# A change to a kernel

A Trainium2 kernel in Tile. Each change is traced through the code before it is run; then its result is given, and at the end why.

## The inputs

From the reference program:

~~~python
D_MODEL = 2048
BATCH = 1
SEQ = 256
DEPTH = 1
CHUNK = 64
D_BRANCH = D_MODEL // 2
HEAD_DIM = 64
RWKV_HEADS = D_BRANCH // HEAD_DIM
ATTN_HEADS = D_BRANCH // HEAD_DIM
LORA_DECAY = 64
LORA_ICLR = 64
DECAY_SCALE = 0.606531
PAST_CHUNKS = 8
PAST = PAST_CHUNKS * CHUNK
BAND = (PAST_CHUNKS + 1) * CHUNK
REL_CLIP = 256
N_BRANCH = 2
NORM_EPS = 1e-6
GN_EPS = 64e-5
IN_SIZES = (D_BRANCH,) * 8 + (D_MODEL,) * 2
D_IN = sum(IN_SIZES)
kernel_name = "hybrid_rwkv7_chunkattn_gated_block"
_first_inputs = setup_inputs
_narrow_inputs = setup_inputs
~~~

The reference program's inputs, by name, type and shape:

~~~text
x: float32 [1, 256, 2048]
pre_norm_g: float32 [1, 2048]
post_norm_g: float32 [1, 2048]
w_in: float32 [1, 2048, 12288]
mu_rkv: float32 [1, 3, 1024]
mu_wa: float32 [1, 2, 2048]
w0: float32 [1, 1024]
w1: float32 [1, 2048, 64]
w2: float32 [1, 64, 1024]
a0: float32 [1, 1024]
a1: float32 [1, 2048, 64]
a2: float32 [1, 64, 1024]
k_k: float32 [1, 1024]
k_a: float32 [1, 1024]
r_k: float32 [1, 16, 64]
ln_x_g: float32 [1, 1024]
ln_x_b: float32 [1, 1024]
rel_bias: float32 [1, 16, 513]
w_branch_rwkv: float32 [1, 1024, 2048]
w_branch_attn: float32 [1, 1024, 2048]
b_merge: float32 [1, 2, 2048]
w_out: float32 [1, 2048, 2048]
~~~

## The kernel

This version passes the check below. Parts that the changes do not touch are left out, as marked.

~~~python
from collections import deque
from contextlib import ExitStack
import concourse.bass as bass
import concourse.tile as tile
from concourse import mybir
from concourse.masks import make_identity
from concourse._compat import with_exitstack
F32 = mybir.dt.float32
F32R = mybir.dt.float32r
AF = mybir.ActivationFunctionType
ALU = mybir.AluOpType
AX = mybir.AxisListType
PSUM = bass.MemoryType.PSUM
DRAM = bass.MemoryType.DRAM
QF = 2
QB = 2
BQ = 2
BD = 1
NR = 3
NH = 4
NL = 4
ZI = 6
NWARM = 11
FIRST = ((0, 1), (1, 1), (2, 2))
ORDER = "q0 r2 v0 z0 v1 r6 r0 z2 q2 q4 q6 z4 r4 z6"
P = 128
D = 2048
DB = 1024
T = 256
C = 64
KT = D // P
KB = DB // P
DECAY = 0.606531
NORM_EPS = 1e-6
GN_EPS = 64e-5
V_PRE, V_MUW, V_MUA = 0, 16, 32
V_MUR, V_MUK, V_MUV = 48, 56, 64
V_A0, V_KK, V_KA, V_RK, V_LG, V_LB = 72, 80, 88, 96, 104, 112
NV = 120
H_A0, H_KA = 0, 8
O_R, O_K, O_V, O_ZR, O_Q, O_KA, O_VA, O_ZA, O_MR, O_MA = (
    0, 1024, 2048, 3072, 4096, 5120, 6144, 7168, 8192, 10240)
@with_exitstack
def kernel_body(ctx: ExitStack, tc, x, xt, vecs, w_in, wa1, w2, a2, w0, rel, w_br, w_ba, w_out, post_g, bm, out):
    nc = tc.nc
    PE, ACT, DVE, POOL = nc.tensor, nc.scalar, nc.vector, nc.gpsimd
    cp = ctx.enter_context(tc.tile_pool(name="cp", bufs=1))
    st = ctx.enter_context(tc.tile_pool(name="st", bufs=3))
    bg = ctx.enter_context(tc.tile_pool(name="bg", bufs=1))
    tp = ctx.enter_context(tc.tile_pool(name="tp", bufs=2))
    pm = ctx.enter_context(tc.tile_pool(name="pm", bufs=2, space=PSUM))
    ps = ctx.enter_context(tc.tile_pool(name="ps", bufs=4, space=PSUM))
    dr = ctx.enter_context(tc.tile_pool(name="dr", bufs=2, space=DRAM))
    def small(name):
        return ps.tile([P, 512], F32, tag="sm", name=name)
    def col(t, o):
        return t[:, o:o + 1]
    ahead = {}
    def queue(ins, go=True):
        e = ins.ins.engine
        if go and e in ahead:
            tc.add_manual_dep(ins.ins, ahead[e].name, mybir.DependencyInfo(
                mybir.DependencyClass.NoSync, mybir.DependencyReason.DATA), reason="queue")
        if go:
            ahead[e] = ins.ins
    def split(h, l, src, go=False):
        queue(ACT.activation(h, src, AF.Copy), go)
        queue(DVE.tensor_tensor(l, src, h.bitcast(F32), op=ALU.subtract), go)
    def w_tile(nm):
        return st.tile([P, 4, 256], F32, tag="raw", name=f"raw_{nm}", bufs=NR)
    def w_load(src, k0, c0, nm):
        t = w_tile(nm)
        nc.sync.dma_start(t, src[k0 * P:(k0 + 4) * P, c0:c0 + 256].rearrange("(k p) c -> p k c", p=P))
        return t
    def wide_chunks(src, c0, nm):
        def load(g):
            t = w_tile(f"{nm}{g}")
            nc.sync.dma_start(t.rearrange("p k c -> p (k c)").rearrange("p (k c) -> p k c", k=2),
                              src[g * 256:(g + 1) * 256, c0:c0 + 512].rearrange("(k p) c -> p k c", p=P))
            return t
        return [lambda g=g: load(g) for g in range(src.shape[0] // 256)]
    def chunks(src, ktiles, c0, nm):
        return [lambda g=g: w_load(src, g * 4, c0, f"{nm}{g}") for g in range(ktiles // 4)]
    vt = cp.tile([P, NV], F32, name="vt")
    nc.scalar.dma_start(vt, vecs)
    raw8 = bg.tile([P, 8, 4, 256], F32, tag="hth", name="raw8")
    hn = []
    hr = [bg.tile([P, n, 2, T], F32R, tag=t, name=f"hr_{t}") for t, n in (("A", 8), ("yrl", 4), ("yrh", 4))]
    xT = [bg.tile([P, 8, T], F32, tag=t, name=f"xT_{t}") for t in ("UV", "R")]
    xs2 = bg.tile([P, 4, T], F32, tag="bon", name="xs2")
    warm = cp.tile([P, 2], F32, name="warm")
    DVE.memset(warm, 1.0)
    ACT.activation(warm[:, 0:1], warm[:, 1:2], AF.Sqrt)
    wo = tp.tile([P, P], F32, tag="kk", name="wo")
# ... lines 95 to 98 left out
    def h_raw(k):
        t = hr[0][:, k] if k < 8 else hr[1 + (k - 8) // 4][:, k % 4]
        return t[:, 0, :], t[:, 1, :]
    def h_norm(k):
        return hn[0][:, k]
    def first_raw(g):
        def f(wh, wl):
            xg = xT[g // 2][:, (g % 2) * 4:(g % 2) * 4 + 4, :]
            raw = raw8[:, 2 * g]
            for k, n in FIRST if g == 0 else ((0, 4),):
                rows = slice((4 * g + k) * P, (4 * g + k + n) * P)
                queue(nc.sync.dma_start(xg[:, k:k + n, :], xt[rows, :].rearrange("(k p) t -> p k t", p=P)))
                queue((nc.sync if g else nc.scalar).dma_start(raw[:, k:k + n, :], w_in[rows, O_K:O_K + 256].rearrange("(k p) c -> p k c", p=P)))
            for k, n in FIRST if g == 0 else ((0, 4),):
                for i in range(k, k + n):
                    kk = 4 * g + i
                    hk = h_raw(kk)
                    queue(ACT.activation(hk[0], xg[:, i, :], AF.Copy, scale=col(vt, V_PRE + kk)), not g)
                    queue(DVE.scalar_tensor_tensor(hk[1], xg[:, i, :], col(vt, V_PRE + kk), hk[0].bitcast(F32),
                                                   op0=ALU.mult, op1=ALU.subtract), not g)
                split(wh[:, k:k + n, :], wl[:, k:k + n, :], raw[:, k:k + n, :], not g)
        f.whole = True
        return f
    def second_raw(g):
        def f(wh, wl):
            raw = raw8[:, 2 * g + 1]
            queue(nc.sync.dma_start(raw, w_in[g * 512:(g + 1) * 512, O_R:O_R + 256].rearrange("(k p) c -> p k c", p=P)))
            split(wh, wl, raw, not g)
            xg = xT[g // 2][:, (g % 2) * 4:(g % 2) * 4 + 4, :]
            if g == 0:
                queue(ACT.activation(xs2, xg, AF.Square))
            else:
                sq = bg.tile([P, 4, T], F32, tag=("v", "s", "v")[g - 1], name=f"xsq{g}")
                ACT.activation(sq, xg, AF.Square)
                DVE.tensor_tensor(xs2, xs2, sq, op=ALU.add)
        f.whole = True
        return f
    ident = cp.tile([P, P], F32, name="ident")
    make_identity(nc, ident)
    rones = tp.tile([P, 2, T], F32, tag="zs", name="rones", bufs=1)
    ones = rones[:, 1, 0:P]
    POOL.memset(ones, 1.0)
    onesb = cp.tile([P, P], F32, name="onesb")
# ... lines 142 to 144 left out
    onesr = cp.tile([P, P], F32R, name="onesr")
    DVE.tensor_copy(onesr, onesb)
    cen = cp.tile([P, P], F32, name="cen")
    DVE.scalar_tensor_tensor(cen, onesb, -1.0 / 64.0, ident, op0=ALU.mult, op1=ALU.add)
    eps = cp.tile([P, 3], F32, name="eps")
# ... lines 150 to 152 left out
    cum = cp.tile([P, 2, 65], F32, name="cum")
# ... lines 154 to 160 left out
    msk = cp.tile([P, 2, C], F32, name="msk")
    mtmp = tp.tile([P, 2, C], F32, tag="ta", name="mtmp")
# ... lines 163 to 166 left out
    m16 = cp.tile([P, C], F32, name="m16")
    POOL.memset(m16, 0.0)
    mt2 = tp.tile([P, C], F32, tag="ta", name="mt2")
# ... lines 170 to 172 left out
            v = t[:, b:b + 16]
            POOL.memset(v, 1.0)
            POOL.affine_select(v, v, pattern=[[0, 16]], compare_op=ALU.is_ge, fill=0.0, base=-(o + b + 16), channel_multiplier=1)
            POOL.affine_select(v, v, pattern=[[0, 16]], compare_op=ALU.is_ge, fill=0.0, base=o + b + 31, channel_multiplier=-1)
    DVE.tensor_copy(m16[64:128], mt2[64:128])
    om = cp.tile([P, 24], F32, name="om")
    DVE.tensor_scalar(om, vt[:, V_MUR:V_MUR + 24], -1.0, 1.0, op0=ALU.mult, op1=ALU.add)
    hv = cp.tile([P, 16], F32, name="hv")
    for o, v in ((H_A0, V_A0), (H_KA, V_KA)):
        DVE.tensor_scalar_mul(hv[:, o:o + 8], vt[:, v:v + 8], 0.5)
    side, back = deque(), deque()
    def step(d, n):
        while n > 0 and d:
            try:
                next(d[0])
                n -= 1
            except StopIteration:
                d.popleft()
    def pump(n):
        nonlocal turn
        turn += 1
        step(side, n)
        if turn % BD == 0:
            step(back, BQ)
    def drain():
        step(side, 10 ** 9)
        step(back, 10 ** 9)
    turn = 0
    plan = []
    def product(nm, raws, act, token_major, done=None, quota=1, before=None, wide=False, first=False):
        plan.append(dict(nm=nm, raws=raws, act=act, tm=token_major, done=done, quota=quota, before=before, wide=wide, first=first))
    def project(nm, c0, done, token_major=False, quota=1, **kw):
        product(nm, chunks(w_in, KT, c0, nm), kw.pop("act", h_norm), token_major, done, quota, **kw)
    def matmuls(acc, q, m, kk, k, wh, wl, first, last):
        a = q["act"](kk)
        ms = slice(m * P, (m + 1) * P)
        o = acc[:, m, 0:256]
        pair = not isinstance(a, tuple)
        if q["wide"]:
            wh, wl = (t.rearrange("p k c -> p (k c)").rearrange("p (k c) -> p k c", k=2) for t in (wh, wl))
# ... lines 213 to 218 left out
        else:
            ops = ((o, wh[:, k, ms], a[0]), (o, wh[:, k, ms], a[1]), (o, wl[:, k, ms], a[0]))
        for n, (d, u, v) in enumerate(ops):
            PE.matmul(d, u, v, start=first and n == 0, stop=last and n == len(ops) - 1)
    def run_plan():
        steps = [(q, g) for g in range(4) for q in plan[:2]] + [(q, g) for q in plan[2:] for g in range(len(q["raws"]))]
        parts = {}
        def prepare(n):
            q, g = steps[n]
            if q is plan[-1] and g == len(q["raws"]) - 1:
                wh = bg.tile([P, 4, 256], F32R, tag="v", name="wh_last")
                wl = bg.tile([P, 4, 256], F32R, tag="bon", name="wl_last")
            else:
                wh, wl = (st.tile([P, 4, 256], F32R, tag=t, name=f"{t}_{q['nm']}{g}", bufs=n) for t, n in (("wh", NH), ("wl", NL)))
# ... lines 233 to 235 left out
            else:
                split(wh, wl, raw())
            parts[n] = (wh, wl)
        ready = 0
        for n, (q, g) in enumerate(steps):
            while ready < len(steps) and ready <= n + 2:
                prepare(ready)
                ready += 1
            if g == 0:
                if q["before"]:
                    q["before"]()
                if q["first"]:
                    q["acc"] = small(f"acc_{q['nm']}").rearrange("p (m t) -> p m t", m=2)
                else:
                    q["acc"] = pm.tile([P, 2, 512], F32, tag="mm", name=f"acc_{q['nm']}")
            acc = q["acc"]
            ng = len(q["raws"])
            if q is plan[-1]:
                if g == ng - 1:
                    for m in range(2):
                        o = acc if not m else small("acc_last").unsqueeze(1).to_broadcast([P, 2, 512])
                        for kk in range(4 * ng):
                            matmuls(o, q, m, kk, kk % 4, *parts[n - ng + 1 + kk // 4], kk == 0, kk == 4 * ng - 1)
                        q["done"](o, m)
            elif q["wide"]:
                for m in range(2):
                    for k in range(2):
                        kk = 2 * g + k
                        matmuls(acc, q, m, kk, k, *parts[n], kk == 0, kk == 2 * ng - 1)
            else:
                if isinstance(q["act"](0), tuple) or q["tm"]:
                    cuts = [range(k, k + i) for k, i in FIRST] if n == 0 else (range(4),)
                else:
                    cuts = ()
                    wh, wl = parts[n]
                    for low in range(2):
                        for m in range(2):
                            for k in range(4):
                                a = q["act"](4 * g + k)
                                ms = slice(m * P, (m + 1) * P)
                                if low:
                                    PE.matmul(acc[:, m, 0:256], wl[:, k, ms], a[:, 0, :], start=False, stop=g == ng - 1 and k == 3)
                                else:
                                    PE.matmul(acc[:, m, :], wh[:, k, ms], a.rearrange("p n t -> p (n t)"), start=g == 0 and k == 0, stop=False)
                for ks in cuts:
                    for m in range(2):
                        for k in ks:
                            kk = 4 * g + k
                            one = q["first"]
                            matmuls(acc, q, m, kk, k, *parts[n], kk == 0 and (m == 0 or not one), kk == 4 * ng - 1 and (m == 1 or not one))
            if q is not plan[-1]:
                pump(q["quota"])
                if g == ng - 1 and q["done"]:
                    q["done"](acc)
    rbc = rones[:, 0, :]
    rb2 = rbc.unsqueeze(1).to_broadcast([P, 2, T])
    def norm_factor():
        DVE.tensor_tensor(xs2[:, 0:2, :], xs2[:, 0:2, :], xs2[:, 2:4, :], op=ALU.add)
        DVE.tensor_tensor(xs2[:, 0, :], xs2[:, 0, :], xs2[:, 1, :], op=ALU.add)
        pb = small("rb")
        PE.matmul(pb[:, :T], ones, xs2[:, 0, :], start=True, stop=True)
        ACT.activation(rbc, pb[:, :T], AF.Sqrt, scale=1.0 / D, bias=eps[:, 0:1])
        DVE.reciprocal(rbc, rbc)
    def normalise():
        hn.append(bg.tile([P, KT, 2, T], F32R, tag="hth", name="hn"))
        for g in range(4):
            xg = xT[g // 2][:, (g % 2) * 4:(g % 2) * 4 + 4, :]
            hg = hn[0][:, 4 * g:4 * g + 4]
            for i in range(4):
                DVE.scalar_tensor_tensor(xg[:, i, :], xg[:, i, :], col(vt, V_PRE + 4 * g + i), rbc, op0=ALU.mult, op1=ALU.mult)
            split(hg[:, :, 0, :], hg[:, :, 1, :], xg)
            yield
        RA.append(bg.tile([P, 2 * DB], F32, tag="R", name="RA"))
        nc.sync.dma_start(RA[0][64:128, DB:2 * DB], a2)
        POOL.memset(RA[0][0:64, DB:2 * DB], 0.0)
    def take(out, acc, raw=False):
        if raw:
            DVE.tensor_tensor(out, acc[:, :, 0:256], rb2, op=ALU.mult)
        else:
            ACT.activation(out, acc[:, :, 256:512], AF.Copy)
            DVE.tensor_tensor(out, acc[:, :, 0:256], out, op=ALU.add)
    w2e = bg.tile([65, DB], F32, tag="w2", name="w2e")
    RA = []
    zw = cp.tile([65, T], F32, name="zw")
    za = cp.tile([P, T], F32, name="za")
# ... lines 321 to 323 left out
    def lora_weights(q):
        if not q:
            ab = bg.tile([P, 8, 256], F32, tag="AB1", name="lab0")
            lab.extend((ab[:, 0:4], ab[:, 4:8]))
        else:
            lab.extend(bg.tile([P, 4, 256], F32, tag=t, name=f"lab_{t}") for t in ("Y", "s"))
        for g in (2 * q, 2 * q + 1):
            queue(nc.sync.dma_start(lab[g][:, :, 0:128], wa1[g * 512:(g + 1) * 512, :].rearrange("(k p) c -> p k c", p=P)))
    def lora_raw(g):
        def f(wh, wl):
            ab = lab[g]
            for n, o in ((0, V_MUW), (1, V_MUA)):
                mu = vt[:, o + 4 * g:o + 4 * g + 4].unsqueeze(2).to_broadcast([P, 4, 64])
                DVE.tensor_tensor(ab[:, :, 128 + 64 * n:192 + 64 * n], ab[:, :, 64 * n:64 * n + 64], mu, op=ALU.mult)
            split(wh, wl, ab)
        f.whole = True
        return f
    def lora_done(acc):
        sh = tp.tile([P, 2, T + 1], F32, tag="xs", name="lsh", bufs=2)
        POOL.memset(sh[:, :, 0:1], 0.0)
        take(sh[:, :, 1:T + 1], acc, True)
        t = tp.tile([P, T], F32, tag="ta", name="lz")
        DVE.tensor_tensor(t, sh[:, 0, 1:T + 1], sh[:, 1, 1:T + 1], op=ALU.subtract)
        DVE.tensor_tensor(t[0:64], t[0:64], sh[0:64, 1, 0:T], op=ALU.add)
        DVE.tensor_tensor(za[64:128], t[64:128], sh[64:128, 1, 0:T], op=ALU.add)
        ACT.activation(zw[0:64, :], t[0:64], AF.Tanh)
    yrt = []
    def yr(j):
        return yrt[0][:, j] if j < 4 else yrt[j // 2 - 1][:, j % 2]
    G = [None, None]
    HS = (slice(0, 64), slice(64, 128))
    SB = cp.tile([P, 4, 2, C], F32, name="SB")
    POOL.memset(SB, 0.0)
    def group_new(g):
        d = {}
        d["AB"] = [bg.tile([P, 2, 4, 4, C], F32, tag=(("AB0", "AB1"), ("yrl", "yrh"))[g][q], name=f"AB{g}{q}") for q in range(2)]
        d["v"] = bg.tile([P, 4, T], F32, tag="v", name=f"v{g}")
        d["bon"] = bg.tile([P, 4, T], F32, tag="bon", name=f"bon{g}")
        d["f"] = bg.tile([P, 4, 4], F32, tag="f", name=f"f{g}", bufs=2)
        d["s"] = bg.tile([P, 2, 512], F32, tag="s", name=f"s{g}")
        d["k"], d["r"] = {}, {}
        return d
    def group_decay(g):
        d = G[g]
        for i in range(2):
            p = small(f"lw{g}{i}")
            PE.matmul(p, zw[0:65, i * P:(i + 1) * P], w2e[0:65, g * 512:(g + 1) * 512], start=True, stop=True)
            ACT.activation(d["s"][:, i, :], p, AF.Tanh, scale=0.5)
            DVE.tensor_scalar(d["s"][:, i, :], d["s"][:, i, :], 0.5, 0.5, op0=ALU.mult, op1=ALU.add)
            yield
    def head_sums(sq, nm):
        hi, lo = (tp.tile([P, 2, T], F32R, tag="ta", name=f"{nm}{n}") for n in "hl")
        split(hi, lo, sq)
        p = small(nm)
        for n, t in enumerate((hi, lo)):
            PE.matmul(p, onesr, t.rearrange("p m t -> p (m t)"), start=n == 0, stop=n == 1)
        return p
    def duo_front(j0):
        g = j0 // 4
        d = G[g]
        q0 = j0 % 4
        qs = slice(q0, q0 + 2)
        k, r = d["k"][q0], d["r"][q0]
        if "A" not in d:
            d["A"] = bg.tile([P, 2, 4, 4, 2, C], F32, tag="A", name=f"A{g}")
            d["UV"] = bg.tile([P, 2, 4, 4, C], F32, tag="UV", name=f"UV{g}")
            for h in range(2):
                POOL.memset(d["UV"][HS[h], h], 0.0)
        AB, A, v, UV = d["AB"][q0 // 2], d["A"], d["v"], d["UV"]
        def ab(n, hs=slice(0, P)):
            return AB[hs, :, :, n, :].rearrange("p j c t -> p (j c) t")
        def ch(t, hs=slice(0, P)):
            return t[hs].rearrange("p j (c t) -> p (j c) t", c=4)
        sq = tp.tile([P, 2, T], F32, tag="kk", name=f"sq{j0}")
        for m in range(2):
            ACT.activation(sq[:, m, :], k[:, m, :], AF.Square, scale=col(vt, V_KK + j0 + m))
        pn = head_sums(sq, f"pn{j0}")
        rn = tp.tile([P, 2, T], F32, tag="rn", name=f"rn{j0}", bufs=1)
        ACT.activation(rn.rearrange("p m t -> p (m t)"), pn, AF.Sqrt)
        yield
        pp = tp.tile([P, 8, 65], F32, tag="pp", name=f"pp{j0}")
        iv = tp.tile([P, 8, C], F32, tag="iv", name=f"iv{j0}", bufs=1)
        ta = tp.tile([P, 2, T], F32, tag="ta", name=f"ta{j0}")
        for m in range(2):
            pc = small(f"pc{j0}{m}")
            for i in range(2):
                PE.matmul(pc[:, i * 130:(i + 1) * 130], d["s"][:, i, (q0 + m) * P:(q0 + m + 1) * P],
                          cum.rearrange("p c t -> p (c t)"), start=True, stop=True)
            pcv = pc[:, 0:260].rearrange("p (c t) -> p c t", c=4)
            ACT.activation(pp[:, 4 * m:4 * m + 4, :], pcv, AF.Exp, scale=-DECAY)
            ACT.activation(iv[:, 4 * m:4 * m + 4, :], pcv[:, :, 1:65], AF.Exp, scale=DECAY)
            pa = small(f"pa{j0}{m}")
            PE.matmul(pa[:, :T], RA[0][:, DB + (j0 + m) * P:DB + (j0 + m + 1) * P], za, start=True, stop=True)
            ACT.activation(ta[:, m, :], pa[:, :T], AF.Tanh, scale=0.5, bias=col(hv, H_A0 + j0 + m))
            yield
# ... lines 419 to 422 left out
        fr = tp.tile([P, 8], F32, tag="fr", name=f"fr{j0}")
# ... lines 424 to 429 left out
        kk = tp.tile([P, 2, T], F32, tag="kk", name=f"kk{j0}")
        for m in range(2):
            DVE.scalar_tensor_tensor(kk[:, m, :], k[:, m, :], col(vt, V_KK + j0 + m), rn[:, m, :], op0=ALU.mult, op1=ALU.mult)
        DVE.scalar_tensor_tensor(ab(0), ch(kk), -1.0, pp[:, :, 0:64], op0=ALU.mult, op1=ALU.mult)
        yield
        DVE.scalar_tensor_tensor(kk, ta, 1.0, kk, op0=ALU.add, op1=ALU.mult)
        for h in range(2):
            DVE.scalar_tensor_tensor(ab(2 + h, HS[h]), ch(kk, HS[h]), 0.5, iv[HS[h]], op0=ALU.mult, op1=ALU.mult)
        yield
        for m in range(2):
            DVE.tensor_scalar(ta[:, m, :], ta[:, m, :], 1.0, col(hv, H_KA + j0 + m), op0=ALU.subtract, op1=ALU.mult)
        DVE.scalar_tensor_tensor(k, ta, 1.0, k, op0=ALU.add, op1=ALU.mult)
        for h in range(2):
            DVE.tensor_tensor(ab(3 - h, HS[h]), ch(k, HS[h]), iv[HS[h]], op=ALU.mult)
        yield
        for m in range(2):
            DVE.scalar_tensor_tensor(r[:, m, :], r[:, m, :], col(vt, V_RK + j0 + m), k[:, m, :], op0=ALU.mult, op1=ALU.mult)
        pb = head_sums(r, f"pb{j0}")
        DVE.tensor_tensor(d["bon"][:, qs, :], pb.rearrange("p (m t) -> p m t", m=2), v[:, qs, :], op=ALU.mult)
        yield
        for m in range(2):
            jj = q0 + m
            pv = small(f"pv{j0}{m}")
            for c in range(4):
                for h in range(2):
                    PE.matmul(pv[HS[1 - h], c * C:(c + 1) * C], v[:, jj, c * C:(c + 1) * C], cen[:, HS[h]], start=True, stop=True)
            ACT.activation(UV[64:128, 0, jj].rearrange("p c v -> p (c v)"), pv[64:128, 0:256], AF.Copy)
            ACT.activation(UV[0:64, 1, jj].rearrange("p c v -> p (c v)"), pv[0:64, 0:256], AF.Copy)
            yield
            pA = [small(f"pA{j0}{m}{h}") for h in range(2)]
            for c in range(4):
                for h in range(2):
                    PE.matmul(pA[h][:, c * P:(c + 1) * P], AB[HS[h], m, c, 2:4, :].rearrange("p a t -> p (a t)"),
                              AB[HS[h], m, c, 0:2, :].rearrange("p a t -> p (a t)"), start=True, stop=True)
            for h in range(2):
# ... lines 465 to 471 left out
    def group_back(g):
        d = G[g]
        AB, A, UV = d["AB"], d["A"], d["UV"]
        Au = A.rearrange("p h j c a t -> p h (j c) a t")
        nb = dr.tile([2, 4, 16, 16, 16], F32, tag="nb", name=f"nb{g}")
        rb = dr.tile([2, 4, 16, 16, 16], F32, tag="rb", name=f"rb{g}")
# ... lines 478 to 481 left out
        N = tp.tile([P, 16, 16], F32, tag="Z2", name=f"N{g}", bufs=3)
        nc.scalar.dma_start(N.rearrange("p i j -> p (i j)"), nb.rearrange("h b u i j -> (h b u) (i j)"))
        S = tp.tile([P, 16, 16], F32, tag="Z2", name=f"S{g}", bufs=3)
        pr = tp.tile([P, 256], F32, tag="kk", name=f"pr{g}")
        POOL.memset(S, 0.0)
        POOL.memset(S.rearrange("p i j -> p (i j)")[:, 0:256:17], 1.0)
        R = RA[0][:, 0:DB].rearrange("p (u t) -> p u t", u=16)
# ... lines 489 to 500 left out
            for b in range(4):
                p0 = 64 * h + 16 * b
                nc.scalar.dma_start(R[p0:p0 + 16, :, 16 * b:16 * b + 16], rb[h, b].rearrange("u i j -> i u j"))
        yield
        Rq = [R[:, q * 8:q * 8 + 8, :] for q in range(2)]
        A2, B2 = [slice(64 * h, 64 * h + 32) for h in range(2)], [slice(64 * h + 32, 64 * h + 64) for h in range(2)]
        p1, p2, p3, p4, Zt, Z2 = ([None, None] for _ in range(6))
        for q in range(2):
            Tj = tp.tile([P, 8, C], F32, tag="pp", name=f"T{g}{q}")
            DVE.transpose(Tj.rearrange("p u t -> p (u t)"), Rq[q].rearrange("p u t -> p (u t)"))
            p1[q] = small(f"z{g}{q}")
            for u in range(8):
                for h in range(2):
                    PE.matmul(p1[q][HS[h], u * C:(u + 1) * C], Au[HS[h], h, q * 8 + u, 0, :], Tj[HS[h], u, :], start=True, stop=True)
        yield
        for q in range(2):
            Zt[q] = tp.tile([P, 8, C], F32, tag="W", name=f"Z{g}{q}", bufs=2)
            DVE.tensor_tensor(Zt[q], p1[q].rearrange("p (u t) -> p u t", u=8), m16.unsqueeze(1).to_broadcast([P, 8, C]), op=ALU.mult)
            p2[q] = small(f"xx{g}{q}")
            for u in range(8):
                for h in range(2):
                    PE.matmul(p2[q][HS[h], u * C:(u + 1) * C], Zt[q][HS[h], u, :], Rq[q][HS[h], u, :], start=True, stop=True)
        yield
        for q in range(2):
            DVE.tensor_tensor(Rq[q], p2[q].rearrange("p (u t) -> p u t", u=8), Rq[q], op=ALU.add)
            T2 = tp.tile([P, 8, 32], F32, tag="Z2", name=f"T2{g}{q}", bufs=3)
            DVE.transpose(T2, Rq[q][:, :, 0:32])
            p3[q] = small(f"z2{g}{q}")
            for u in range(8):
                for h in range(2):
                    PE.matmul(p3[q][B2[h], u * 32:(u + 1) * 32], Au[A2[h], h, q * 8 + u, 0, 32:64], T2[A2[h], u, :], start=True, stop=True)
        yield
        for q in range(2):
            Z2 = tp.tile([P, 8, 32], F32, tag="Z2", name=f"Z2{g}{q}", bufs=3)
            ACT.activation(Z2[32:64].rearrange("p u t -> p (u t)"), p3[q][32:64, 0:256], AF.Copy)
            DVE.tensor_copy(Z2[96:128].rearrange("p u t -> p (u t)"), p3[q][96:128, 0:256])
            p4[q] = small(f"x2{g}{q}")
            for u in range(8):
                for h in range(2):
                    PE.matmul(p4[q][A2[h], u * 32:(u + 1) * 32], Z2[B2[h], u, :], Rq[q][B2[h], u, 32:64], start=True, stop=True)
        yield
        for q in range(2):
            ACT.activation(Rq[q][0:32, :, 32:64], p4[q][0:32, 0:256].rearrange("p (u t) -> p u t", u=8), AF.Copy)
            DVE.tensor_copy(Rq[q][64:96, :, 32:64], p4[q][64:96, 0:256].rearrange("p (u t) -> p u t", u=8))
        yield
        BTs = []
        for c in range(3):
            BTs.append(tp.tile([P, 4, P], F32, tag="BT", name=f"BT{g}{c}", bufs=3))
            pt = small(f"pt{g}{c}")
            for jj in range(4):
                PE.transpose(pt[:, jj * P:(jj + 1) * P], AB[jj // 2][:, jj % 2, c, 2:4, :].rearrange("p a t -> p (a t)"), ident)
            ACT.activation(BTs[c].rearrange("p j t -> p (j t)"), pt, AF.Copy)
        yield
        Y = bg.tile([P, 4, 4, C], F32, tag=("Y", "v")[g], name=f"Y{g}")
        d["Y"] = Y
        for c in range(4):
            pw = small(f"pw{g}{c}")
            for jj in range(4):
                for h in range(2):
                    PE.matmul(pw[HS[h], jj * C:(jj + 1) * C], A[:, h, jj, c, 0, :], UV[:, h, jj, c, :], start=jj == 0, stop=jj == 3 and not c)
            for jj in range(4):
                for h in range(2):
                    if c:
                        PE.matmul(pw[HS[h], jj * C:(jj + 1) * C], AB[jj // 2][:, jj % 2, c, 0, :], SB[:, jj, h, :], start=False, stop=jj == 3)
            W = tp.tile([P, 4, C], F32, tag="W", name=f"W{g}{c}", bufs=2)
            ACT.activation(W.rearrange("p j t -> p (j t)"), pw[:, 0:256], AF.Copy)
            pu = small(f"pu{g}{c}")
            for jj in range(4):
                for h in range(2):
                    PE.matmul(pu[HS[h], jj * C:(jj + 1) * C], R[HS[h], jj * 4 + c, :], W[HS[h], jj, :], start=True, stop=True)
            puv = pu[:, 0:256].rearrange("p (j t) -> p j t", j=4)
            DVE.tensor_copy(UV[HS[0], 0, :, c], puv[HS[0]])
            ACT.activation(UV[HS[1], 1, :, c], puv[HS[1]], AF.Copy)
            yield
            py = small(f"py{g}{c}")
            for jj in range(4):
                for h in range(2):
                    if c:
                        PE.matmul(py[HS[h], jj * C:(jj + 1) * C], SB[:, jj, h, :], AB[jj // 2][:, jj % 2, c, 1, :], start=jj == 0, stop=False)
            if c < 3:
                pg = small(f"pg{g}{c}")
                for jj in range(4):
                    for h in range(2):
                        PE.matmul(pg[HS[h], jj * C:(jj + 1) * C], BTs[c][:, jj, HS[h]], UV[:, h, jj, c, :], start=True, stop=True)
            for jj in range(4):
                for h in range(2):
                    PE.matmul(py[HS[h], jj * C:(jj + 1) * C], UV[:, h, jj, c, :], A[:, h, jj, c, 1, :], start=jj == 0 and not c, stop=jj == 3)
            if c < 3:
                pgv = pg[:, 0:256].rearrange("p (j t) -> p j t", j=4)
                for h in range(2):
                    fb = d["f"][HS[h], :, c].unsqueeze(2).to_broadcast([C, 4, C])
                    src = pgv[HS[h]]
                    sh = SB[HS[h], :, h, :]
                    if c:
                        DVE.tensor_tensor(sh, src, sh, op=ALU.add)
                        src = sh
                    DVE.tensor_tensor(sh, src, fb, op=ALU.mult)
            ACT.activation(Y[:, :, c, :], py[:, 0:256].rearrange("p (j t) -> p j t", j=4), AF.Copy)
            yield
        Yf = Y.rearrange("p j c t -> p j (c t)")
        for q in range(2):
            sq = tp.tile([P, 2, T], F32, tag="kk", name=f"ysq{g}{q}")
            ACT.activation(sq, Yf[:, 2 * q:2 * q + 2, :], AF.Square, scale=0.125)
            pvr = small(f"pvr{g}{q}")
            for m in range(2):
                PE.matmul(pvr[:, m * T:(m + 1) * T], onesb, sq[:, m, :], start=True, stop=True)
            rs = tp.tile([P, 2, T], F32, tag="pp", name=f"rs{g}{q}")
            ACT.activation(rs.rearrange("p m t -> p (m t)"), pvr, AF.Sqrt, bias=eps[:, 1:2])
            d[f"rs{q}"] = rs
        yield
        for q in range(2):
            for m in range(2):
                jj = 2 * q + m
# ... lines 614 to 618 left out
                DVE.scalar_tensor_tensor(Yf[:, jj, :], Yf[:, jj, :], col(vt, V_LB + j), d["bon"][:, jj, :], op0=ALU.add, op1=ALU.add)
                yield
        d["ready"] = True
    def rkv(j0, what):
# ... lines 623 to 625 left out
        def done(acc):
            nmk = "rkv"[what]
            xs = tp.tile([P, 2, T + 1], F32, tag="xs", name=f"xs{nmk}{j0}", bufs=2)
            POOL.memset(xs[:, :, 0:1], 0.0)
            take(xs[:, :, 1:T + 1], acc, j0 == 0 or (j0, what) == (2, 1))
            if what == 2:
                dst = d["v"][:, q0:q0 + 2, :]
            else:
                dst = tp.tile([P, 2, T], F32, tag=nmk, name=f"{nmk}{j0}")
                d[nmk][q0] = dst
            for m in range(2):
                j = j0 + m
                ACT.activation(dst[:, m, :], xs[:, m, 1:T + 1], AF.Copy, scale=col(om, 8 * what + j))
                DVE.scalar_tensor_tensor(dst[:, m, :], xs[:, m, 0:T], col(vt, V_MUR + 8 * what + j), dst[:, m, :], op0=ALU.mult, op1=ALU.add)
            if what == 2:
                side.append(duo_front(j0))
        return done
    kept = []
    def r0_done(acc):
        norm_factor()
        side.append(normalise())
        G[0] = group_new(0)
        nc.sync.dma_start(w2e[0:64, :], w2)
        nc.sync.dma_start(w2e[64:65, :], w0)
        rkv(0, 1)(kept[0])
        rkv(0, 0)(acc)
    product("k0", [first_raw(q) for q in range(4)], h_raw, False, kept.append, first=True)
    product("r0", [second_raw(q) for q in range(4)], h_raw, False, r0_done, first=True)
    def v0_raw(g):
        def f():
            t = w_tile(f"v0{g}")
            queue(nc.sync.dma_start(t, w_in[g * 512:(g + 1) * 512, O_V:O_V + 256].rearrange("(k p) c -> p k c", p=P)))
            if g in (1, 2):
                lora_weights(g - 1)
            return t
        return f
    product("v0", [v0_raw(g) for g in range(4)], h_raw, False, lambda acc: rkv(0, 2)(acc), quota=0)
    def lora_end(acc):
        lora_done(acc)
        side.insert(0, group_decay(0))
    product("lora", [lora_raw(q) for q in range(4)], h_raw, False, lora_end)
    def project_rkv(j0):
        def fresh():
            if j0 == 4:
                G[1] = group_new(1)
                side.append(group_decay(1))
        project(f"k{j0}", O_K + j0 * P, lambda acc: rkv(j0, 1)(acc), quota=QF, before=fresh, act=h_raw if j0 == 2 else h_norm)
        project(f"r{j0}", O_R + j0 * P, lambda acc: rkv(j0, 0)(acc), quota=QF)
        project(f"v{j0}", O_V + j0 * P, lambda acc: rkv(j0, 2)(acc), quota=QF)
    def z_gate(acc, nm, z):
        take(z, acc)
        th = tp.tile([P, 2, T], F32, tag="ta", name=f"th{nm}")
        ACT.activation(th, z, AF.Tanh, scale=0.5)
        DVE.scalar_tensor_tensor(z, th, 1.0, z, op0=ALU.add, op1=ALU.mult)
        return z
    def gate(j0, z):
        y = G[j0 // 4]["Y"].rearrange("p j c t -> p j (c t)")[:, j0 % 4:j0 % 4 + 2, :]
        DVE.scalar_tensor_tensor(z, y, 0.5, z, op0=ALU.mult, op1=ALU.mult)
        hl = yrt[0][:, j0:j0 + 2] if j0 < 4 else yrt[j0 // 2 - 1]
        split(hl[:, :, 0, :], hl[:, :, 1, :], z)
        yield
    def project_zr(j0):
        def done(acc):
            if not yrt:
                yrt.extend(bg.tile([P, n, 2, T], F32R, tag=t, name=f"yr_{t}") for t, n in (("AB1", 4), ("w2", 2), ("s", 2)))
            z = tp.tile([P, 2, T], F32, tag="iv" if j0 == ZI else "xs", name=f"zr{j0}", bufs=1 if j0 == ZI else 2)
            z_gate(acc, f"r{j0}", z)
            if "ready" in G[j0 // 4]:
                step([gate(j0, z)], 1)
            else:
                back.append(gate(j0, z))
        project(f"zr{j0}", O_ZR + j0 * P, done, quota=QB)
    va = []
    def project_va(n):
        def done(acc):
            ACT.activation(va[0][:, n * 512:(n + 1) * 512], acc[:, 0, :], AF.Copy)
            DVE.tensor_copy(va[1][:, n * 512:(n + 1) * 512], acc[:, 1, :])
        def first_va():
            t = bg.tile([P, 2, DB], F32, tag="AB0", name="va")
            va.extend((t[:, 0, :], t[:, 1, :]))
        product(f"va{n}", wide_chunks(w_in, O_VA + n * 512, f"va{n}"), h_norm, True, done, quota=QB, before=None if n else first_va, wide=True)
    ya = []
    def attend(j0, q, k, z):
        E = bg.tile([P, 4, T], F32, tag=("Y", "bon")[j0 // 2 % 2], name=f"E{j0}")
        nc.scalar.dma_start(E, bass.AP(rel.tensor, 2 * j0 * 513 + 129, [[1, P], [513, 4], [1, T]]))
        POOL.memset(E[0:64, :, 0:64], -1e30)
        yield
        spans = (slice(0, 128), slice(128, 384))
        mxs = []
        for m in range(2):
            j = j0 + m
            pS = [small(f"pS{j}{h}") for h in range(2)]
            for h in range(2):
# ... lines 719 to 721 left out
            S = att[0][:, 2 * m:2 * m + 2, :]
            mx = tp.tile([P, 4, 3], F32, tag="mx", name=f"mx{j}")
            mxs.append(mx)
            for h in range(2):
                DVE.scalar_tensor_tensor(S[:, h, 0:128], pS[h][:, 0:128], 0.125, E[:, 2 * m + h, 0:128][:, ::-1], op0=ALU.mult, op1=ALU.add)
                DVE.scalar_tensor_tensor(S[:, h, 128:384], pS[h][:, 128:384], 0.125, E[:, 2 * m + h, :][:, ::-1], op0=ALU.mult, op1=ALU.add)
            for n, cs in enumerate(spans):
                DVE.tensor_reduce(mx[:, 2 * n:2 * n + 2, 0], S[:, :, cs], axis=AX.X, op=ALU.max, negate=True)
            yield
        for m in range(2):
            S, mx = att[0][:, 2 * m:2 * m + 2, :], mxs[m]
            for n, cs in enumerate(spans):
                for h in range(2):
                    ACT.activation(S[:, h, cs], S[:, h, cs], AF.Exp, bias=mx[:, 2 * n + h, 0:1], accum_out=mx[:, 2 * n + h, 1:2])
            DVE.reciprocal(mx[:, :, 2], mx[:, :, 1])
            for n, cs in enumerate(spans):
                for h in range(2):
                    DVE.tensor_scalar_mul(S[:, h, cs], S[:, h, cs], mx[:, 2 * n + h, 2:3])
            yield
        for m in range(2):
            S = att[0][:, 2 * m:2 * m + 2, :]
# ... lines 743 to 749 left out
        for m in range(2):
            for n, c0, c1 in ((0, 0, 256), (1, 256, 384)):
                for h in range(2):
                    vc = slice((2 * (j0 + m) + h) * C, (2 * (j0 + m) + h + 1) * C)
                    PE.matmul(po[m][HS[h], 128 * n:256], va[n][:, vc], att[1][:, 2 * m + h, c0:c1], start=not n, stop=bool(n))
        yield
        for m in range(2):
            j = j0 + m
            yg = tp.tile([P, T], F32, tag="rn", name=f"ya{j}", bufs=1)
# ... lines 759 to 761 left out
    tiles = {j0: {} for j0 in range(0, 8, 2)}
    def place(n):
        while not att:
            step(back, 1)
        return late[0][:, n]
    late = []
    def got(j0, **kw):
        t = tiles[j0]
        t.update(kw)
        if len(t) == 3:
            a = attend(j0, t["q"], t["k"], t["z"])
            (back if ya else later).append(a)
    def project_qk(j0):
        def done(what, tag):
            def f(acc):
                if j0 < 4:
                    t = tp.tile([P, 2, T], F32, tag=tag, name=f"a{what}{j0}")
                else:
                    t = place(j0 - 4 + (what == "k"))
                take(t, acc)
                got(j0, **{what: t})
            return f
        project(f"q{j0}", O_Q + j0 * P, done("q", "k"), quota=QB)
        project(f"ak{j0}", O_KA + j0 * P, done("k", "r"), quota=QB)
    def project_za(j0):
        def done(acc):
            if j0 < 4:
                z = tp.tile([P, 2, T], F32, tag="BT" if j0 else "zs", name=f"za{j0}", bufs=3 if j0 else 1)
            else:
                z = place(2 + j0 // 2)
            got(j0, z=z_gate(acc, f"a{j0}", z))
        project(f"za{j0}", O_ZA + j0 * P, done, quota=QB)
    later = []
    att = []
    def start_att():
        late.append(bg.tile([P, 6, 2, T], F32, tag="A", name="late"))
        att.extend(bg.tile([P, 4, 384], F32, tag=t, name=f"att_{t}") for t in ("yrl", "yrh"))
        ya.extend(bg.tile([P, 4, 2, T], F32R, tag=t, name=f"ya_{t}") for t in ("UV", "R"))
        back.extend(later)
        later.clear()
        yield
# ... lines 803 to 808 left out
    def start_merge():
        drain()
        mg.append(bg.tile([P, KT, T], F32R, tag="A", name="mgh"))
        mg.extend(bg.tile([P, KB, T], F32R, tag=t, name=f"mgl_{t}") for t in ("AB0", "yrl"))
    def turn_merged(c, t):
        for i in range(2):
            pm_t = small(f"tm{c}{i}")
            for u in range(2):
                for m in range(2):
                    PE.transpose(pm_t[:, u * T + m * P:u * T + (m + 1) * P], t[:, m, (2 * i + u) * P:(2 * i + u + 1) * P], ident)
            j = 4 * c + 2 * i
            split(mg[0][:, j:j + 2, :], mg[1 + j // 8][:, j % 8:j % 8 + 2, :], pm_t.rearrange("p (u t) -> p u t", u=2))
            yield
    for c in range(4):
        ts = {}
        def load_bias(w, c=c, ts=ts):
            def f():
                if not (c or w):
                    start_merge()
                bb = tp.tile([P, 512], F32, tag="bb", name=f"bb{w}{c}")
                ts["b"] = bb
                tc.keep_in_program_order(nc.sync.dma_start(bb, bm[w * D + c * 512:w * D + (c + 1) * 512].partition_broadcast(P)))
                if not w:
                    if c % 2:
                        ts[0], ts[1] = (bg.tile([P, 2, 512], F32, tag=t, name=f"g{c}_{t}") for t in ("Y", "bon"))
                    else:
                        g = bg.tile([P, 2, 2, 512], F32, tag="yrh", name=f"g{c}")
                        ts[0], ts[1] = g[:, 0], g[:, 1]
            return f
        def dm(w, c=c, ts=ts):
            def f(acc):
                t = ts[w]
                DVE.tensor_tensor(t, acc, ts["b"].unsqueeze(1).to_broadcast([P, 2, 512]), op=ALU.add)
                ACT.activation(t, t, AF.Tanh, scale=0.5)
            return f
        def du(w, c=c, ts=ts):
            def f(acc):
                DVE.scalar_tensor_tensor(ts[w], ts[w], 1.0, acc, op0=ALU.add, op1=ALU.mult)
                if w:
                    DVE.tensor_tensor(ts[0], ts[0], ts[1], op=ALU.add)
                    back.append(turn_merged(c, ts[0]))
            return f
        def wide(nm, src, k0, act, done, before=None):
            product(nm, wide_chunks(src, k0, nm), act, True, done, before=before, wide=True)
        wide(f"mr{c}", w_in, O_MR + c * 512, h_norm, dm(0), load_bias(0))
        wide(f"ma{c}", w_in, O_MA + c * 512, h_norm, dm(1), load_bias(1))
# ... lines 855 to 857 left out
    def start_out():
        fin["x"] = [bg.tile([P, D], F32, tag=t, name=f"xr_{t}") for t in ("yrh", "AB1")]
        fin["og"] = bg.tile([P, 2, D], F32, tag="hth", name="og")
        fin["gb"] = bg.tile([P, D], F32, tag="UV", name="gb")
        fin["so"] = cp.tile([P, 2, 5], F32, name="so")
        fin["sv"] = cp.tile([P, 2, 3], F32, name="sv")
        nc.scalar.dma_start(fin["gb"], post_g.partition_broadcast(P))
        for i in range(2):
            nc.scalar.dma_start(fin["x"][i], x[i * P:(i + 1) * P, :])
    def out_part(acc, cs, n, i):
        jk = tp.tile([P, 512], F32, tag="kk", name=f"jk{n}{i}")
        ACT.activation(jk[:, 0:cs.stop - cs.start], acc, AF.Square, accum_out=fin["so"][:, i, n:n + 1])
        DVE.tensor_tensor(fin["og"][:, i, cs], acc, fin["gb"][:, cs], op=ALU.mult)
    def out_last(acc, i):
        sv, og, xr, cs = fin["sv"][:, i, :], fin["og"], fin["x"][i], slice(1792, 2048)
        jk = tp.tile([P, 512], F32, tag="kk", name=f"jk4{i}")
# ... lines 874 to 877 left out
        cuts = [(0, 256), (256, 768), (768, 1280), (1280, 1792), (1792, 2048)]
        for n, (c0, c1) in enumerate(cuts):
            cs = slice(c0, c1)
            if n == 2 and i == 1:
                ACT.activation(og[:, i, cs], og[:, i, cs], AF.Copy, scale=sv[:, 2:3])
                POOL.tensor_tensor(xr[:, cs], og[:, i, cs], xr[:, cs], op=ALU.add)
            else:
                DVE.scalar_tensor_tensor(xr[:, cs], og[:, i, cs], sv[:, 2:3], xr[:, cs], op0=ALU.mult, op1=ALU.add)
        if i == 1:
            cuts[2:4] = cuts[3], cuts[2]
        for n, (c0, c1) in enumerate(cuts):
            (nc.sync, nc.scalar)[n % 2].dma_start(out[i * P:(i + 1) * P, c0:c1], xr[:, c0:c1])
    def wide_done(n):
        def f(acc):
            for i in range(2):
                out_part(acc[:, i, :], slice(n * 512, (n + 1) * 512), n, i)
        return f
    def out_done(acc):
        for i in range(2):
            out_part(acc[:, i, 0:256], slice(1536, 1792), 3, i)
            sv = fin["sv"][:, i, 0:1]
            DVE.tensor_reduce(sv, fin["so"][:, i, 0:4], axis=AX.X, op=ALU.add)
            DVE.tensor_scalar(sv, sv, 1.0 / D, eps[:, 2:3], op0=ALU.mult, op1=ALU.add)
    def mg_act(k):
        return mg[0][:, k, :], mg[1 + k // 8][:, k % 8, :]
    for n in range(3):
        product(f"o{n}", wide_chunks(w_out, n * 512, f"o{n}"), mg_act, True, wide_done(n), before=None if n else start_out, wide=True)
# ... lines 905 to 907 left out
def kernel(**inputs):
# ... lines 909 to 912 left out
    def cols(v):
        return v.reshape(-1, P).T
    mu = a["mu_rkv"][0]
    vecs = np.ascontiguousarray(np.concatenate([
# ... lines 917 to 928 left out
    for n, v in arrays.items():
        ins[n + "_d"] = v
        args.append(nc.dram_tensor(n + "_d", v.shape, F32, kind="ExternalInput").ap())
    out = nc.dram_tensor("out_d", (T, D), F32, kind="ExternalOutput").ap()
    with tile.TileContext(nc, schedule_with_timeline_sim=True) as tc:
        kernel_body(tc, *args, out)
    r = run_bass_kernel_spmd(nc, [ins], core_ids=[0])
    return r.results[0]["out_d"].reshape(1, T, D)
~~~

## The check

Each version is built for the chip and then run in the instruction-level simulator with its race detector on. The run must end, and the outputs must be finite and agree with the reference within bounds. A version can fail by a data race, a semaphore race, a deadlock, NaN or inf, wrong values, a read of memory that it has not written, or a refusal by the build. The simulator fills memory that was never written with NaN and refuses most reads of bytes that still belong to an earlier tile. Tile gives a tile its slot at its first write; tiles of one tag take their slots in the order in which the code first writes them, while other ready work may be reordered; a deadlock over slots is found when the kernel is built.

## Change 1, to the kernel above

~~~diff
--- before.py
+++ after.py
@@ -184,8 +184,7 @@
     def step(d, n):
         while n > 0 and d:
             try:
-                next(d[0])
-                n -= 1
+                n -= next(d[0]) or 1
             except StopIteration:
                 d.popleft()
     def pump(n):
@@ -365,17 +364,21 @@
         return d
     def group_decay(g):
         d = G[g]
+        if not g:
+            yield QF
         for i in range(2):
             p = small(f"lw{g}{i}")
             PE.matmul(p, zw[0:65, i * P:(i + 1) * P], w2e[0:65, g * 512:(g + 1) * 512], start=True, stop=True)
             ACT.activation(d["s"][:, i, :], p, AF.Tanh, scale=0.5)
             DVE.tensor_scalar(d["s"][:, i, :], d["s"][:, i, :], 0.5, 0.5, op0=ALU.mult, op1=ALU.add)
             yield
-    def head_sums(sq, nm):
+    def head_parts(sq, nm):
         hi, lo = (tp.tile([P, 2, T], F32R, tag="ta", name=f"{nm}{n}") for n in "hl")
         split(hi, lo, sq)
+        return hi, lo
+    def head_sums(parts, nm):
         p = small(nm)
-        for n, t in enumerate((hi, lo)):
+        for n, t in enumerate(parts):
             PE.matmul(p, onesr, t.rearrange("p m t -> p (m t)"), start=n == 0, stop=n == 1)
         return p
     def duo_front(j0):
@@ -397,7 +400,9 @@
         sq = tp.tile([P, 2, T], F32, tag="kk", name=f"sq{j0}")
         for m in range(2):
             ACT.activation(sq[:, m, :], k[:, m, :], AF.Square, scale=col(vt, V_KK + j0 + m))
-        pn = head_sums(sq, f"pn{j0}")
+        parts = head_parts(sq, f"pn{j0}")
+        yield
+        pn = head_sums(parts, f"pn{j0}")
         rn = tp.tile([P, 2, T], F32, tag="rn", name=f"rn{j0}", bufs=1)
         ACT.activation(rn.rearrange("p m t -> p (m t)"), pn, AF.Sqrt)
         yield
@@ -444,7 +449,9 @@
         yield
         for m in range(2):
             DVE.scalar_tensor_tensor(r[:, m, :], r[:, m, :], col(vt, V_RK + j0 + m), k[:, m, :], op0=ALU.mult, op1=ALU.mult)
-        pb = head_sums(r, f"pb{j0}")
+        parts = head_parts(r, f"pb{j0}")
+        yield
+        pb = head_sums(parts, f"pb{j0}")
         DVE.tensor_tensor(d["bon"][:, qs, :], pb.rearrange("p (m t) -> p m t", m=2), v[:, qs, :], op=ALU.mult)
         yield
         for m in range(2):
@@ -512,7 +519,7 @@
             for u in range(8):
                 for h in range(2):
                     PE.matmul(p1[q][HS[h], u * C:(u + 1) * C], Au[HS[h], h, q * 8 + u, 0, :], Tj[HS[h], u, :], start=True, stop=True)
-        yield
+        yield BQ
         for q in range(2):
             Zt[q] = tp.tile([P, 8, C], F32, tag="W", name=f"Z{g}{q}", bufs=2)
             DVE.tensor_tensor(Zt[q], p1[q].rearrange("p (u t) -> p u t", u=8), m16.unsqueeze(1).to_broadcast([P, 8, C]), op=ALU.mult)
@@ -520,7 +527,7 @@
             for u in range(8):
                 for h in range(2):
                     PE.matmul(p2[q][HS[h], u * C:(u + 1) * C], Zt[q][HS[h], u, :], Rq[q][HS[h], u, :], start=True, stop=True)
-        yield
+        yield BQ
         for q in range(2):
             DVE.tensor_tensor(Rq[q], p2[q].rearrange("p (u t) -> p u t", u=8), Rq[q], op=ALU.add)
             T2 = tp.tile([P, 8, 32], F32, tag="Z2", name=f"T2{g}{q}", bufs=3)
@@ -529,7 +536,7 @@
             for u in range(8):
                 for h in range(2):
                     PE.matmul(p3[q][B2[h], u * 32:(u + 1) * 32], Au[A2[h], h, q * 8 + u, 0, 32:64], T2[A2[h], u, :], start=True, stop=True)
-        yield
+        yield BQ
         for q in range(2):
             Z2 = tp.tile([P, 8, 32], F32, tag="Z2", name=f"Z2{g}{q}", bufs=3)
             ACT.activation(Z2[32:64].rearrange("p u t -> p (u t)"), p3[q][32:64, 0:256], AF.Copy)
@@ -538,11 +545,11 @@
             for u in range(8):
                 for h in range(2):
                     PE.matmul(p4[q][A2[h], u * 32:(u + 1) * 32], Z2[B2[h], u, :], Rq[q][B2[h], u, 32:64], start=True, stop=True)
-        yield
+        yield BQ
         for q in range(2):
             ACT.activation(Rq[q][0:32, :, 32:64], p4[q][0:32, 0:256].rearrange("p (u t) -> p u t", u=8), AF.Copy)
             DVE.tensor_copy(Rq[q][64:96, :, 32:64], p4[q][64:96, 0:256].rearrange("p (u t) -> p u t", u=8))
-        yield
+        yield BQ
         BTs = []
         for c in range(3):
             BTs.append(tp.tile([P, 4, P], F32, tag="BT", name=f"BT{g}{c}", bufs=3))
@@ -550,7 +557,7 @@
             for jj in range(4):
                 PE.transpose(pt[:, jj * P:(jj + 1) * P], AB[jj // 2][:, jj % 2, c, 2:4, :].rearrange("p a t -> p (a t)"), ident)
             ACT.activation(BTs[c].rearrange("p j t -> p (j t)"), pt, AF.Copy)
-        yield
+        yield BQ
         Y = bg.tile([P, 4, 4, C], F32, tag=("Y", "v")[g], name=f"Y{g}")
         d["Y"] = Y
         for c in range(4):
@@ -564,6 +571,7 @@
                         PE.matmul(pw[HS[h], jj * C:(jj + 1) * C], AB[jj // 2][:, jj % 2, c, 0, :], SB[:, jj, h, :], start=False, stop=jj == 3)
             W = tp.tile([P, 4, C], F32, tag="W", name=f"W{g}{c}", bufs=2)
             ACT.activation(W.rearrange("p j t -> p (j t)"), pw[:, 0:256], AF.Copy)
+            yield BQ
             pu = small(f"pu{g}{c}")
             for jj in range(4):
                 for h in range(2):
@@ -571,7 +579,7 @@
             puv = pu[:, 0:256].rearrange("p (j t) -> p j t", j=4)
             DVE.tensor_copy(UV[HS[0], 0, :, c], puv[HS[0]])
             ACT.activation(UV[HS[1], 1, :, c], puv[HS[1]], AF.Copy)
-            yield
+            yield BQ
             py = small(f"py{g}{c}")
             for jj in range(4):
                 for h in range(2):
@@ -596,7 +604,7 @@
                         src = sh
                     DVE.tensor_tensor(sh, src, fb, op=ALU.mult)
             ACT.activation(Y[:, :, c, :], py[:, 0:256].rearrange("p (j t) -> p j t", j=4), AF.Copy)
-            yield
+            yield BQ
         Yf = Y.rearrange("p j c t -> p j (c t)")
         for q in range(2):
             sq = tp.tile([P, 2, T], F32, tag="kk", name=f"ysq{g}{q}")
~~~

### Trace

1. Hunks in order.
- `step`: `n -= next(d[0]) or 1`; a bare yield costs 1, `yield 2` costs 2.
- `group_decay`: for g = 0 a leading `yield QF`.
- `head_sums` splits into `head_parts` (tag "ta", two tiles) and the two matmuls into an "sm" tile.
- `duo_front`: a yield between parts and sums, twice (pn and pb).
- `group_back`: six `yield` become `yield BQ`; a new `yield BQ` after W; both other yields of the c loop become `yield BQ`. No shape, operand or index changes; what changes is the order in which the code writes tiles of shared tags.

2. Does `step` still end? `next` gives None or 2, so n falls on every trip. It can reach -1, which `while n > 0` ends. `step([gate(j0, z)], 1)` passes a list, but `gate` yields once, so `popleft` is not reached. `drain` starts from 10**9 and empties both deques. Closed.

3. `group_decay(0)`: during lora (quota 1) `normalise` takes four nexts. `lora_end` then puts the decay in front. The first pump of k2 meets `yield QF` and stops; the second runs i = 0 and 1; the third ends it, runs the tail of `normalise` (RA) and starts `duo_front(0)`. d["s"] is written before the pc matmuls read it. Closed.

4. Do hi and lo stay intact over the new yield? "ta" has 2 slots; both tiles keep a reader, so Tile keeps the slots until the matmuls. The next "ta" write of this generator, `ta{j0}`, follows pn in code. `z_gate` also uses "ta", but its th does not feed pn, and the matmuls may be scheduled ahead. Closed for values. The operands of the matmul are unchanged: onesr and F32R tiles.

5. Front length: printed yields in `duo_front` were 1 + 2 + 4 (ab(0), ab(2+h), ab(3-h), bon) + per m one after pv and presumably one in the omitted lines after pA: about 11, now 13. Lines 419 to 429 are partly left out and may hold more. The calls that order the projections are left out too; `fresh` and the tokens of ORDER (qk, zr, va, za) suggest k2 r2 v2 k4 r4 v4 k6 r6 v6 before ORDER. Each has 4 groups, one pump each, 2 units of side and 2 of back.

6. Front(0) demand in k2..v2: 4 + 13 = 17 of 24 units, so it ends before k4. The k and r tags (2 slots) meet their third tiles at k4 and r4, after the last reads of k0 and r0. Closed for these tags.

7. When does `group_back(0)` run? It can only follow the front of j0 = 2 (the append is in omitted lines). Number pumps from the first of k4. Front(2) with 13 units ends at pump 7; before the change 11 units, pump 6.
Old back: 1 (after the R loads) + 6 + 8 = 15 nexts to the last read of UV0 and A0, at 2 per pump: about pump 13. The bon0 reads need 5 more: about pump 15.
New back: pump 7 takes the R yield and p1; p2 8, p3 9, p4 10, copies 11, BT 12; then three pumps for each c: c0 13 to 15, c1 16 to 18, c2 19 to 21, c3 22 to 24; the bon0 reads come at 25 to 27. Hidden yields in the omitted part of the back only push this later.

8. What does group 1 write meanwhile? v4 ends at pump 12 and appends `duo_front(4)`, which starts at pump 13. Its tiles: `d["UV"]` tag "UV", `d["A"]` tag "A", `d["bon"]` tag "bon", all in bg with bufs=1. The slots are those of UV0, A0 and bon0.
Old, counting only the printed yields: pb at unit 7 (pump 16), pv40 at unit 8 (16), pA40 at unit 9 (17), against the old back's reads at about 13 and 15. By this count the passing order had only a few pumps of margin.
New: pb at unit 9 (pump 17), pv40 at unit 10 (17), pA40 pair at unit 11 (18), pv41 at 12 (18), while `group_back(0)` is still in c = 1.

9. Is that merely a wait, since ready work may be reordered? `POOL.memset(d["UV"][HS[h], h], 0.0)` for UV1 waits for the last read of UV0, at code pump 24. That alone closes no cycle. The PSUM tag does need a count: `ps` has bufs=4 for "sm".
- pb4 is read by `DVE.tensor_tensor(d["bon"][:, qs, :], pb...)`. bon1 needs the slot of bon0, which the back reads at pumps 25 to 27. pb4 holds one bank.
- pv40 is read by `ACT.activation(UV[64:128, 0, jj]...)`, needing UV1, whose slot UV0 keeps. Second bank.
- pA40 for h = 0 and 1 is evacuated into A1 (omitted lines; these are the pA tiles' evident destination), needing A0's slot. Third and fourth banks.
All four first writes are matmuls whose inputs (onesr, hi, lo, v, cen, AB1) do not depend on the back, so nothing makes them impossible.

10. What does the back need next? The tile behind `puv` of UV0, `pw` and `py` for c = 2 and 3, `pg` for c = 2, then `pvr`, are all "sm" tiles whose first writes come in code after pA40. Tiles of one tag take slots in code order, so pw{0}{2} cannot take a bank ahead of pA40. The four banks wait for UV0, A0 and bon0 to be released; their release waits for matmuls of c = 2 and 3, which wait for a bank. That is a cycle.

11. Does a hidden yield in the front save it? Each adds half a pump to front(4), but also half to front(2), hence to the start of the back; the gap of 6 pumps or more between pA40 (18) and the end of c = 3 (24) stays. Correction to the margin: with two hidden yields pA40 moves to 19 and the back to 25, the same result. An omitted line that drains `back` before front(4), or another plan order, would prevent it, and none is printed: `fresh` does not drain.

12. Remaining places. W (2 slots) held over the new yield is read by pu only; pw is free after the ACT copy. Au, Rq and Z2 logic is unchanged. SB updates keep their order. The operands and PSUM groups keep their flags and banks. No value fault shows.

13. Weighing: arithmetic and operands are untouched; the code order of the single-slot group tiles against the slowed `group_back(0)` is the fault. The slot cycle over "sm" with UV, A and bon is met when the kernel is built, before any value exists. The uncertainty is in omitted lines (the plan order and the end of `duo_front`). The forecast is a deadlock over slots.

Verdict before the run: it deadlocks (chance of passing: 24 in 100).

### Result

The version deadlocked.

~~~text
DeadlockException: Deadlock detected!
Tile UV1_1799 (needed by I-1800, InstMemset from kernel.py::394) is waiting for a slot of tag 'UV' of pool 'bg' (bufs=1); all of that tag's slots are held by UV0_886.
Tile bon1_1238 (needed by I-2099, InstTensorTensor from kernel.py::455) is waiting for a slot of tag 'bon' of pool 'bg' (bufs=1); all of that tag's slots are held by bon0_476.
Tile A1_1798 (needed by I-2154, InstTensorTensor from kernel.py::472) is waiting for a slot of tag 'A' of pool 'bg' (bufs=1); all of that tag's slots are held by A0_885.
Tile pg00_2157 (needed by I-2158, InstMatmult from kernel.py::592) is waiting for a slot of tag 'sm' of pool 'ps' (bufs=4); all of that tag's slots are held by pA400_2144, pA401_2145, pb4_2096, pv40_2133.
Tile va_3016 (needed by I-3343, InstActivation from kernel.py::709) is waiting for a slot of tag 'AB0' of pool 'bg' (bufs=1); all of that tag's slots are held by AB00_473.
Tile acc_zr6_3785 (needed by I-3786, InstMatmult from kernel.py::278) is waiting for a slot of tag 'mm' of pool 'pm' (bufs=2); all of that tag's slots are held by acc_va0_3017, acc_va1_3526.
Tile wh_zr00_3833 (needed by I-3837, InstActivation from kernel.py::67) is waiting for a slot of tag 'wh' of pool 'st' (bufs=4); all of that tag's slots are held by wh_zr60_3735, wh_zr61_3756, wh_zr62_3779, wh_zr63_3805.
Tile raw_zr03_3968 (needed by I-3969, InstDMACopy from kernel.py::73) is waiting for a slot of tag 'raw' of pool 'st' (bufs=3); all of that tag's slots are held by raw_zr00_3835, raw_zr01_3873, raw_zr02_3926.
If the tiles on a line above must be live at the same time, raise bufs= for their tag or give some of them another tag.
  line 941, in kernel: with tile.TileContext(nc, schedule_with_timeline_sim=True) as tc:
~~~

## Trying a fix

Steps 9 and 10 found this cycle. pb4, pv40, pA400 and pA401 fill sm's four banks, waiting on bon0, UV0 and A0; the starved tile is pg00, already at c = 0. A repair must put group_back(0) ahead of pb4 in code order.

~~~diff
--- before.py
+++ after.py
@@ -450,4 +450,6 @@
         for m in range(2):
             DVE.scalar_tensor_tensor(r[:, m, :], r[:, m, :], col(vt, V_RK + j0 + m), k[:, m, :], op0=ALU.mult, op1=ALU.mult)
+        while g and back and "ready" not in G[0]:
+            step(back, 1)
         parts = head_parts(r, f"pb{j0}")
         yield
~~~

Every sm tile of group_back(0) now precedes pb4, pv40 and the pA40 pair, so bon0, UV0 and A0 can be released first. The split yields stay, and so does the pacing outside this catch-up. The guard on back prevents an endless loop. The risk is that left-out lines append group_back(0) later than front(2), or that a shared tp tag meets a new order; both look unlikely. No operand changes. Chance of passing: 78 in 100.

The patched version passed the check.

The run confirms the cycle, and the patch removes it; the patched version was not run on a chip. It adds more order than needed: "must put group_back(0) ahead of pb4" is too strong, since pb4 alone leaves three banks, so the back's reads of UV0 and A0 could instead precede pv40. What remains of `group_back(0)` is written in one piece at that point, without its pacing. The forecast's "unlikely" guessed at left-out lines.

## Why change 1 failed

The deciding rule, that tiles of one tag are first written in code order, stands under "The check": a matmul of the back cannot take an "sm" bank ahead of the front's earlier tiles. Before the change, only pacing protected these lines. At two segments a pump, `group_back(0)` stayed far enough ahead of `duo_front(4)`; no printed line enforced that order.

On a chip. The build stops while the instructions are being ordered, so no program exists and nothing reaches a chip.

The trace in hindsight. The forecast was right, by the right cycle. Steps 9 and 10 decided it, naming exactly the four holders that the message prints. Step 8's "still in c = 1" is false: the blocked tile is `pg00`, in c = 0, and its id follows pA401 closely. Step 8 also puts pb and pv40 in one pump and the pA40 pair in the next. The ids show otherwise: pv40_2133 comes over thirty ids after I-2099, while pA400_2144 follows pv40's eight matmuls and two copies directly, so pv40 and the pA pair share a pump and pb4 was written before it. Step 10's answer to what the back needs next, tiles of c = 2 and 3, misses the same place: the first blocked matmul is I-2158 of c = 0. Step 2's "n falls on every trip" leaves out the trip that ends a generator, which shortens the deque instead. The pump numbers of steps 7, 8, 9 and 11 rested on left-out yields and an inferred plan order. The message settles that A1 is the destination in question and that no drain comes first. The margin of the order before the change was not measured.

To carry over. When generators that share a tag are re-paced, list at each interleaving which tiles of that tag wait, to be released, on slots that another generator has yet to free, and check that this other generator can still get a slot of the shared tag.
